# A change to a kernel

A Trainium2 kernel in Tile. Each change is traced through the code before it is run; then its result is given, and at the end why.

## The inputs

From the reference program:

~~~python
D_MODEL = 1024
BATCH = 1
SEQ = 256
DEPTH = 2
GRID_W = 64
CTX_LEN = 256
SSM_GROUP_CH = 16
SSM_GROUPS = 16
SSM_WIDTH = SSM_GROUPS * SSM_GROUP_CH
SSM_STATE = 64
DT_MIN = 0.001
DT_MAX = 0.1
FNET_GROUPS = 4
FNET_GROUP_CH = 64
FNET_WIDTH = FNET_GROUPS * FNET_GROUP_CH
NA_HEADS = 8
NA_HEAD_DIM = 64
NA_WIDTH = NA_HEADS * NA_HEAD_DIM
WIN_ROWS = 8
WIN_COLS = 16
ROPE_THETA = 10000.0
N_BRANCH = 3
D_FF = 2816
N_MOD = 9
LN_EPS = 1e-6
DN_ALPHA = (2 * DEPTH) ** 0.25
DN_BETA = (8 * DEPTH) ** -0.25
COL_SSM = 0
COL_K = COL_SSM + SSM_WIDTH
COL_V = COL_K + NA_WIDTH
COL_CTX_END = COL_V + NA_WIDTH
COL_FNET = COL_CTX_END
COL_Q = COL_FNET + FNET_WIDTH
COL_GATE = COL_Q + NA_WIDTH
W_IN = COL_GATE + N_BRANCH * D_MODEL
kernel_name = 'hybrid_s5_fnet_natten_macaron_deepnorm'
~~~

The reference program's inputs, by name, type and shape:

~~~text
x: float32 [1, 256, 1024]
c: float32 [1, 1024]
ctx: float32 [1, 256, 1024]
c_ctx: float32 [1024]
w_mod: float32 [2, 1024, 9216]
b_mod: float32 [2, 9216]
ln_g: float32 [2, 3, 1024]
ln_b: float32 [2, 3, 1024]
ffn_w_gate: float32 [2, 2, 1024, 2816]
ffn_w_up: float32 [2, 2, 1024, 2816]
ffn_w_down: float32 [2, 2, 2816, 1024]
w_in: float32 [2, 1024, 5120]
ssm_log_dt: float32 [2, 2, 16]
ssm_a_re: float32 [2, 2, 16, 64]
ssm_a_im: float32 [2, 2, 16, 64]
ssm_b_re: float32 [2, 2, 16, 64, 16]
ssm_b_im: float32 [2, 2, 16, 64, 16]
ssm_c_re: float32 [2, 2, 16, 16, 64]
ssm_c_im: float32 [2, 2, 16, 16, 64]
ssm_d: float32 [2, 256]
ssm_w_glu: float32 [2, 256, 256]
ssm_b_glu: float32 [2, 256]
na_rpb: float32 [2, 8, 15, 31]
w_br_ssm: float32 [2, 256, 1024]
w_br_fnet: float32 [2, 256, 1024]
w_br_na: float32 [2, 512, 1024]
w_out: float32 [2, 1024, 1024]
~~~

## The kernel

This version passes the check below. Parts that the changes do not touch are left out, as marked.

~~~python
from contextlib import ExitStack
import numpy as np
import concourse.bass as bass
import concourse.tile as tile
from concourse import mybir
from concourse.masks import make_identity
F32 = mybir.dt.float32
F32R = mybir.dt.float32r
I32 = mybir.dt.int32
AF = mybir.ActivationFunctionType
OP = mybir.AluOpType
D = 1024
DFF = 2816
NFF = DFF // 128
DEPTH = 2
KT = 8
LN_EPS = 1e-6
ALPHA = (2 * DEPTH) ** 0.25
TT_S = {0: 0, 1: 0, 2: 1, 3: 1}
Z_PR, Z_PI, Z_T, Z_F, Z_RHO, ZN = 0, 36, 72, 200, 208, 212
S_C, S_T, S_R, SN = 512, 1088, 1600, 1604
class Kernel:
    def __init__(self, tc, ctx, I, out):
        self.tc, self.nc, self.I, self.out = tc, tc.nc, I, out
        E = ctx.enter_context
        P = lambda **k: E(tc.tile_pool(**k))
        self.const = P(name="const", bufs=1)
        self.wraw = P(name="wraw", bufs=4)
        self.whl = P(name="whl", bufs=4)
        self.sm = P(name="sm", bufs=6)
        self.dram = P(name="dram", bufs=1, space=bass.MemoryType.DRAM)
    def early(self):
        return self.tc.high_priority(offset=self.tc.cur_priority - self.mark)
    def pool(self, es, name, side="left"):
        return es.enter_context(self.tc.tile_pool(name=name, bufs=1, reuse_waits="tile", side=side))
    def psum(self, es, **n):
        for k, b in n.items():
            setattr(self, "ps" + k, es.enter_context(self.tc.tile_pool(
                name="ps" + k, bufs=b, space=bass.MemoryType.PSUM, reuse_waits="tile",
                side="right" if k == "g" else "left")))
    def chunk(self, ap, n=2048, pool=None, bufs=None):
# ... lines 42 to 44 left out
        for o in range(0, n, 1024):
            m = min(1024, n - o)
            raw = self.wraw.tile([128, 1024], F32, name="raw", tag="raw")
            nc.sync.dma_start(raw[:, :m], ap[:, o:o + m])
            hi = pool.tile([128, 1024], F32R, name="whi", tag="whi", bufs=bufs)
            lo = pool.tile([128, 1024], F32R, name="wlo", tag="wlo", bufs=bufs)
            nc.scalar.copy(hi[:, :m], raw[:, :m])
            self.nlo += 1
            e = nc.gpsimd if self.pool_lo and self.nlo % self.pool_lo == 0 else nc.vector
            e.tensor_sub(lo[:, :m], raw[:, :m], hi[:, :m].bitcast(F32))
            res.append((hi, lo))
        return res
    def mm3(self, ps, a, b, start, stop):
        mm = self.nc.tensor.matmul
        mm(ps, a[0], b[0], start=start, stop=False)
        mm(ps, a[0], b[1], start=False, stop=False)
        mm(ps, a[1], b[0], start=False, stop=stop)
    def setup(self, pool):
        nc, I, C = self.nc, self.I, self.const
        self.h = C.tile([128, 4, D], F32, name="h")
        self.ident = C.tile([128, 128], F32, name="ident")
        make_identity(nc, self.ident)
        self.mhalf = C.tile([128, 1], F32, name="mhalf")
        nc.vector.memset(self.mhalf, -0.5)
        self.gates = {}
        cr = pool.tile([128, KT, 32], F32, name="cr")
        nc.sync.dma_start(cr, I["cT"])
        self.cT = C.tile([128, KT, 32], F32, name="cTs")
        nc.scalar.activation(self.cT, cr, AF.Silu)
        self.cb = C.tile([128, 2, D], F32, name="cb")
        self.bmT = C.tile([128, DEPTH, 72], F32, name="bmT")
        nc.sync.dma_start(self.bmT, I["b_modT"])
        self.modT = C.tile([128, 48, 2], F32, name="modT", bufs=2)
        self.modT = {0: self.modT}
        self.uhi = C.tile([128, KT, 512], F32R, name="uhi")
        self.ulo = C.tile([128, KT, 512], F32R, name="ulo")
# ... lines 81 to 85 left out
    def mod_chunk(self, l, n, pool=None, tag="d"):
        nc, I = self.nc, self.I
        if l not in self.modT:
            self.modT[l] = self.const.tile([128, 48, 2], F32, name="modT", tag="modT", bufs=2)
        psum = getattr(self, "ps" + tag)
        ps = psum.tile([128, 512], F32, name="pm", tag=tag)
        for r in range(2):
            src = I["w_mod"][l, n, r].rearrange("p q c -> p (q c)")
            if pool:
                w = pool.tile([128, 4, 512], F32, name="wm", tag="wm", bufs=4)
                nc.sync.dma_start(w.rearrange("p q c -> p (q c)"), src)
                w = [w[:, q] for q in range(4)]
            else:
                w = []
                for o in (0, 1024):
                    raw = self.wraw.tile([128, 1024], F32, name="raw", tag="raw")
                    nc.sync.dma_start(raw, src[:, o:o + 1024])
                    w += [raw[:, :512], raw[:, 512:]]
            for q in range(4):
                nc.tensor.matmul(ps[32 * q:32 * q + 32], self.cT[:, 4 * r + q], w[q], start=r == 0, stop=r == 1,
                                 tile_position=(0, 32 * q))
            if r == 0:
                yield
        sb = self.sm.tile([128, 512], F32, name="msb", tag="msb", bufs=1)
        nc.scalar.copy(sb, ps)
        yield
        pt = psum.tile([128, 4, 128], F32, name="pmt", tag=tag)
        for j in range(4):
            nc.tensor.transpose(pt[:, j], sb[:, 128 * j:128 * j + 128], self.ident)
        res = self.sm.tile([128, 2, 4], F32, name="mred", tag="mred", bufs=2)
        nc.vector.tensor_reduce(res, pt.rearrange("p j (q r) -> p r j q", q=4)[:, 0:2],
                                axis=mybir.AxisListType.X, op=OP.add)
        self.mod_out(l, n, res, psum, tag)
    def mod_out(self, l, n, res, psum, tag):
# ... lines 120 to 122 left out
        if i % 3 != 2:
            slot = 8 * (i - i // 3) + 4 * half
            V.scalar_tensor_tensor(self.modT[l][:, slot:slot + 4].rearrange("p b s -> p s b"), res,
                                   1.0 if i % 3 == 1 else 0.0, bias, op0=OP.add, op1=OP.add)
            return
        V.tensor_add(res, res, bias)
        pt = psum.tile([8, 128], F32, name="pgt", tag=tag)
        nc.tensor.transpose(pt, res.rearrange("p s b -> p (s b)"), self.ident)
        row = self.sm.tile([8, 128], F32, name="grw", tag="grw", bufs=1)
        V.tensor_scalar(row, pt, 1.0 if i == 5 else 0.5, None, op0=OP.mult)
        if (l, i) not in self.gdram:
            self.gdram[l, i] = self.dram.tile([2, D], F32, name=f"gd{l}{i}")
# ... lines 135 to 137 left out
    def mod_dve(self, l, n):
        nc, I = self.nc, self.I
        V = nc.vector
        if l not in self.modT:
            self.modT[l] = self.const.tile([128, 48, 2], F32, name="modT", tag="modT", bufs=2)
        res = self.sm.tile([128, 2, 2, 4], F32, name="mres", tag="mres", bufs=3)
        i, half = divmod(n, 2)
        for b in range(4):
            raw = self.wraw.tile([128, 1024], F32, name="raw", tag="raw")
            nc.sync.dma_start(raw, I["w_modT"][l, n, b])
            junk = self.psd.tile([128, 512], F32, name="pj", tag="d")
# ... lines 149 to 156 left out
    def bn(self, tt, ch):
        if ch == 0 or tt not in self.bst:
            self.bst[tt] = self.sm.tile([128, 2, 6], F32, name="bst", tag="bst")
        self.nc.vector.bn_stats(self.bst[tt][:, ch], self.h[:, tt, 512 * ch:512 * ch + 512])
    def rsqrt(self, var, scale):
        nc = self.nc
        v = self.sm.tile([128, 2], F32, name="nv", tag="nv")
        nc.vector.tensor_scalar(v[:, 0:1], var, scale, LN_EPS, op0=OP.mult, op1=OP.add)
        nc.gpsimd.tensor_tensor(v[:, 1:2], v[:, 0:1], self.mhalf, op=OP.pow)
        return v[:, 1:2]
    def row_stats(self, tt):
        mv = self.sm.tile([128, 2], F32, name="mv", tag="mv")
        self.nc.vector.bn_aggr(mv, self.bst.pop(tt))
        return mv[:, 0:1], self.rsqrt(mv[:, 1:2], 1.0)
    def normed(self, pool, tt, nmu, rs, bufs=2):
        nc = self.nc
        xn = pool.tile([128, D], F32, name="xn", tag="xn", bufs=bufs)
        nb = self.sm.tile([128, 1], F32, name="nb", tag="nb")
        nc.vector.tensor_mul(nb, nmu, rs)
        nc.scalar.activation(xn, self.h[:, tt], AF.Identity, bias=nb, scale=rs)
        return xn
    def modulate(self, pool, l, slot, tt, xn, gs=(0, 1), dve=0):
        nc = self.nc
        s = TT_S[tt]
        cs = slice(128 * tt, 128 * tt + 128)
        for g in gs:
            pt = self.psd.tile([128, 4, 128], F32, name="put", tag="d")
            for j in range(4):
                nc.tensor.transpose(pt[:, j], xn[:, 128 * (4 * g + j):128 * (4 * g + j) + 128], self.ident)
            v = pool.tile([128, 4, 128], F32, name="uv", tag="uv", bufs=2)
            for j in range(4):
# ... lines 188 to 194 left out
            ks = slice(4 * g, 4 * g + 4)
            nc.vector.tensor_copy(self.uhi[:, ks, cs], v)
            (nc.vector if dve else nc.gpsimd).tensor_sub(self.ulo[:, ks, cs], v, self.uhi[:, ks, cs].bitcast(F32))
    def load_gate(self, pool, l, gate, streams):
        nc, r = self.nc, {}
        for s in streams:
            t = pool.tile([128, D], F32, name=f"gbc{s}", tag=f"gbc{s}", bufs=1)
            nc.sync.dma_start(t, self.gdram[l, gate][s:s + 1, :].to_broadcast([128, D]))
            r[s] = t
        return r
    def load_norm(self, pool, l, i):
        nc, I, r = self.nc, self.I, {}
        r["g"] = pool.tile([128, D], F32, name="lng", tag="lng", bufs=1)
        nc.sync.dma_start(r["g"], I["ln_g"][l, i:i + 1].to_broadcast([128, D]))
        r["b"] = pool.tile([128, D], F32, name="lnb", tag="lnb", bufs=1)
        nc.sync.dma_start(r["b"], I["ln_b"][l, i:i + 1].to_broadcast([128, D]))
        return r
    def evac(self, pool, nrm, tt, ch, ps, first, final):
        nc = self.nc
        cs = slice(512 * ch, 512 * ch + 512)
        t = pool.tile([128, 512], F32, name="ev", tag="ev", bufs=2)
        nc.vector.tensor_mul(t, ps, nrm[TT_S[tt]][:, cs])
        hh = self.h[:, tt, cs]
        if first:
            nc.vector.scalar_tensor_tensor(hh, hh, ALPHA, t, op0=OP.mult, op1=OP.add)
        else:
            nc.vector.tensor_add(hh, hh, t)
        if final:
            self.bn(tt, ch)
    def boundary(self, pool, nrm, tt, nxt):
# ... lines 225 to 227 left out
        xn = pool.tile([128, D], F32, name="xn1", tag="xn", bufs=2)
        q = sm.tile([128, 3], F32, name="q", tag="q")
        nc.vector.scalar_tensor_tensor(xn, h, mu, nrm["g"], op0=OP.subtract, op1=OP.mult)
        nc.vector.scalar_tensor_tensor(h, xn, rs, nrm["b"], op0=OP.mult, op1=OP.add, accum_out=q[:, 0:1])
        if nxt is None:
            nc.sync.dma_start(self.out[128 * tt:128 * tt + 128], h)
            return
        nc.vector.tensor_scalar(q[:, 1:2], q[:, 0:1], -1.0 / D, None, op0=OP.mult)
        nc.scalar.activation(xn, h, AF.Square, bias=q[:, 1:2], accum_out=q[:, 2:3])
        self.modulate(pool, *nxt, tt, self.normed(pool, tt, q[:, 1:2], self.rsqrt(q[:, 2:3], 1.0 / D)))
    def ffn(self, l, f, tiles, nxt, mid, begun=None, post=()):
        tc, nc, I = self.tc, self.nc, self.I
        T = 128 * len(tiles)
        gate = 2 if f == 0 else 8
        with ExitStack() as es:
# ... lines 243 to 248 left out
            for fh in range(2):
# ... lines 250 to 252 left out
                def hook():
                    for steps, a, b in mid[fh]:
                        if a <= done[0] < b:
                            for i in range(len(steps) * (done[0] - a) // (b - a),
                                           len(steps) * (done[0] + 1 - a) // (b - a)):
                                steps[i]()
                    done[0] += 1
# ... lines 260 to 266 left out
                for m in range(n, 11):
                    W, PS = self.gate_load(l, f, [11 * fh + m])
# ... lines 269 to 276 left out
                for ch in range(2):
                    last = fh == 1 and ch == 1
                    ps = {t: (self.psg.tile([128, 512], F32, name="pd", tag="g") if last else
                              self.psd.tile([128, 512], F32, name="pd", tag="d")) for t in tiles}
                    ws = {}
                    def step(k, t):
                        i = tiles.index(t)
                        hi, lo = ws[k]
                        self.mm3(ps[t], (gt[k][:, 0, 128 * i:128 * i + 128], gt[k][:, 1, 128 * i:128 * i + 128]),
                                 (hi, lo), start=k == 0, stop=k == 10)
# ... lines 287 to 301 left out
                    for t in tiles:
                        for k in range(11):
                            step(k, t)
                        self.evac(pool, nrm, t, ch, ps[t], False, True)
                        if t < 2:
                            self.boundary(bp, nrm, t, nxt)
# ... lines 308 to 312 left out
    def gate_load(self, l, f, ms, outer=False):
        ap = self.I["w_gu"]
        W = {}
        for m, kh in [(m, kh) for kh in range(2) for m in ms] if outer else [(m, kh) for m in ms for kh in range(2)]:
            W[m - ms[0], kh] = lambda m=m, kh=kh: self.chunk(ap[l, f, m, :, 1024 * kh:1024 * kh + 1024], 1024)[0]
        PS = [[self.psg.tile([128, 512], F32, name="p" + x, tag="g") for x in "gu"] for m in ms]
        return (W if outer else {k: w() for k, w in W.items()}), PS
    def gate_mm(self, W, PS, a, b, hook=None, khs=(0, 1)):
        for c, kh in [(c, kh) for c in range(len(PS)) for kh in khs]:
            hi, lo = W[c, kh]
            for j in range(4):
                k = 4 * kh + j
                u = (self.uhi[:, k, a:b], self.ulo[:, k, a:b])
                for i in range(2):
                    o = 512 * i + 128 * j
                    self.mm3(PS[c][i][:, a:b], (hi[:, o:o + 128], lo[:, o:o + 128]), u, start=k == 0, stop=k == 7)
            if hook:
                hook()
    def gate_out(self, pool, PS, T):
        nc, gt = self.nc, []
        for pg, pu in PS:
            sg = pool.tile([128, 512], F32, name="sg", tag="sg", bufs=2)
            nc.scalar.activation(sg[:, :T], pg[:, :T], AF.Silu)
            nc.vector.tensor_mul(sg[:, :T], sg[:, :T], pu[:, :T])
            gg = pool.tile([128, 2, 512], F32R, name="gT", tag="gT", bufs=11)
            nc.scalar.copy(gg[:, 0, :T], sg[:, :T])
            nc.vector.tensor_sub(gg[:, 1, :T], sg[:, :T], gg[:, 0, :T].bitcast(F32))
            gt.append(gg)
        return gt
    def exp_acc(self, W, out, x):
        V = self.nc.vector
        MAGIC = 12582912.0
# ... lines 345 to 363 left out
    def sincos(self, W, sn, cs, x):
        V = self.nc.vector
        MAGIC = 12582912.0
# ... lines 367 to 379 left out
        for i in range(1, 15):
            fact.append(fact[-1] * i)
        a, b = W("ta"), W("tb")
        V.tensor_scalar(a, q, 1 / fact[13], None, op0=OP.mult)
# ... lines 384 to 393 left out
        V.tensor_mul(a, a, a)
        V.tensor_scalar(cs, a, -2.0, 1.0, op0=OP.mult, op1=OP.add)
    def zoh(self, pool):
        nc, I = self.nc, self.I
        V, G = nc.vector, nc.gpsimd
        self.zd = self.dram.tile([DEPTH, 8, 128, ZN], F32, name="zd")
        n = 32 * DEPTH
        def W(name, dt=F32, shape=(n,)):
            return pool.tile([128, *shape], dt, name=name, tag=name, bufs=1)
        prm = pool.tile([128, 3, n], F32, name="prm")
        nc.sync.dma_start(prm, I["ssm_a"])
        sgn = pool.tile([128, 1], F32, name="sgn")
        nc.sync.dma_start(sgn, I["sgn"])
        ldt, are, aim = prm[:, 0], prm[:, 1], prm[:, 2]
# ... lines 408 to 426 left out
        def cmul(outr, outi, ar, ai, br, bi, k):
            x = tmp[:, :k]
            b0 = lambda z: z[:, None, :].to_broadcast([128, k, n])
            G.tensor_mul(x, ai, b0(bi))
            G.tensor_mul(outr, ar, b0(br))
            G.tensor_sub(outr, outr, x)
            G.tensor_mul(x, ai, b0(br))
            G.tensor_mul(outi, ar, b0(bi))
            G.tensor_add(outi, outi, x)
# ... lines 436 to 442 left out
        T = {}
# ... lines 444 to 472 left out
        for i in range(2):
            G.tensor_mul(f[:, i], f[:, i], den)
        pk = W("pk", shape=(DEPTH, 8, ZN))
        for l in range(DEPTH):
            cols = slice(32 * l, 32 * l + 32)
            def put(off, src, signed, j=1, es=slice(0, 4)):
                o = pk[:, l, :, off:off + 4 * j].rearrange("p w (j e) -> p w j e", e=4)[:, :, :, es]
                z = src.rearrange("p j (w e) -> p w j e", e=4)[:, :, :, es]
                if signed:
                    G.tensor_scalar(o, z, sgn, None, op0=OP.mult)
                else:
                    G.tensor_copy(o, z)
# ... lines 485 to 492 left out
            put(Z_RHO, rho[:, None, cols], 0)
            nc.gpsimd.dma_start(self.zd[l].rearrange("u p z -> p u z"), pk[:, l])
    def ssm_params(self, l, units, stack):
        nc, I = self.nc, self.I
        q = {}
        def first():
            pool = q["pool"] = self.pool(stack, f"sp{l}")
            q["nsg"] = pool.tile([128, 1], F32, name="nsg")
            nc.sync.dma_start(q["nsg"], I["nsgn"])
            q["dd"] = pool.tile([16, 16, 16], F32, name="dd")
            dr = pool.tile([16, 16, 16], F32, name="dr", tag="kk", bufs=1)
            nc.sync.dma_start(dr.rearrange("p g c -> p (g c)"), I["ssm_d"][l:l + 1].to_broadcast([16, 256]))
            nc.gpsimd.tensor_mul(q["dd"], dr, self.ident[:16, None, :16].to_broadcast([16, 16, 16]))
        steps = [first]
        for i, u in enumerate(units):
            steps.append(lambda u=u: self.ssm_prep(l, q["pool"], u, q))
            if i:
                steps.append(lambda u=units[i - 1]: self.ssm_s1(l, q["pool"], u, q))
        return steps + [lambda: self.ssm_s1(l, q["pool"], units[-1], q)]
    def ssm_prep(self, l, pool, u, q):
        nc, I = self.nc, self.I
        G = nc.gpsimd
        T = lambda nm, shape, bufs=1: pool.tile(shape, F32, name=nm, tag=nm, bufs=bufs)
        prm = T("sprm", [128, 4, 4, 16])
        nc.gpsimd.dma_start(prm, I["ssm_bc"][l, u])
        Z = T("zk", [128, ZN])
# ... lines 519 to 553 left out
    def ssm_s1(self, l, pool, u, q):
        nc = self.nc
        st, bb, wbs, ca = q.pop(u)
        pt = self.psd.tile([128, 4, 128], F32, name="pst", tag="d")
        for c in range(4):
            nc.tensor.transpose(pt[:, c], wbs[:, c, c // 2:c // 2 + 8].rearrange("p s c -> p (s c)"), self.ident)
        nc.scalar.copy(st[:, :512], pt.rearrange("p c k -> p (c k)"))
        pk = self.psd.tile([16, 4, 8, 16], F32, name="psk", tag="d")
        for c in range(4):
            nc.tensor.matmul(pk[:, c], bb[:, 0, c], ca[:, c, c // 2:c // 2 + 8], start=True, stop=True)
        kk = pool.tile([16, 2, 15, 16], F32, name="kk", tag="kk", bufs=1)
        nc.scalar.copy(kk[:, :, 0:8], pk[:, 2:4])
        nc.scalar.copy(kk[:, :, 8:15], pk[:, 0:2, 1:8])
        nc.vector.tensor_add(kk[:, :, 7], kk[:, :, 7], pk[:, 0:2, 0])
        nc.vector.tensor_add(kk[:, :, 7], kk[:, :, 7], q["dd"][:, 2 * u:2 * u + 2])
        self.kd[l, u] = self.dram.tile([16, 2, 240], F32, name=f"kd{l}{u}")
        nc.gpsimd.dma_start(self.kd[l, u], kk.rearrange("p g b c -> p g (b c)"))
        self.sd[l, u] = self.dram.tile([128, SN], F32, name=f"sd{l}{u}")
        nc.scalar.dma_start(self.sd[l, u], st)
    def ssm_s2(self, l, pool, u, U):
        nc = self.nc
        V = nc.vector
        T = lambda nm, shape, bufs=1: pool.tile(shape, F32, name=nm, tag=nm, bufs=bufs)
# ... lines 577 to 579 left out
        base = self.kd[l, u][:]
        nc.sync.dma_start(mt, bass.AP(tensor=base.tensor, offset=base.offset,
                                      ap=[[16, 8], [480, 16], [240, 2], [1, 128]]))
        rho = T("rho", [128, 4, 64])
        nc.gpsimd.tensor_mul(rho, st[:, S_R:S_R + 4, None].to_broadcast([128, 4, 64]),
                             self.msk[:, None, :].to_broadcast([128, 4, 64]))
        H = T("H", [128, 4, 64], 2)
        nc.gpsimd.memset(H[:, 0:2, 32:33], 0.0)
        nc.gpsimd.memset(H[:, 2:4, 63:64], 0.0)
        pv = self.pss.tile([128, 4, 64], F32, name="psv", tag="s")
        for c in range(4):
            g = 2 * (u % 4) + c % 2
            rhs = U[:, g].rearrange("p (h n) -> p h n", h=2)[:, ::-1, :] if c < 2 else U[:, g, ::-1]
            nc.tensor.matmul(pv[:, c], st[:, 128 * c:128 * c + 128], rhs, start=True, stop=True)
        tc_, ts = (st[:, S_T + 256 * i:S_T + 256 * i + 256].rearrange("p (c n) -> p c n", c=4) for i in range(2))
        x1, x2, gs = T("x1", [128, 4, 64]), T("x2", [128, 4, 64]), T("gs", [128, 4, 64])
# ... lines 596 to 607 left out
        V.tensor_sub(H[:, 2:4, 62::-1], x1[:, 2:4, 0:63], x2[:, 2:4, 0:63])
        return st, mt, H, U
    def ssm_s3(self, u, q, yh, NR):
        nc = self.nc
        st, mt, H, U = q
        ca = st[:, S_C:S_C + 576].rearrange("p (c j k) -> p c j k", c=4, j=9)
        py = self.pss.tile([64, 2, 128], F32, name="psy", tag="s")
        for g in range(2):
            mm = nc.tensor.matmul
            mm(py[:NR, g], U[:, 2 * (u % 4) + g, :NR], mt[:, g], start=True, stop=False)
            mm(py[:NR, g], H[:, g, :NR], ca[:, g, 1:9], start=False, stop=False)
            mm(py[:NR, g], H[:, 2 + g, :NR], ca[:, 2 + g, 0:8], start=False, stop=True)
        for g in range(2):
            ch = 32 * (u % 4) + 16 * g
            nc.scalar.copy(yh[:NR, :, ch:ch + 16], py[:NR, g].rearrange("n (t c) -> n t c", t=8))
    def ssm_stream(self, l, pool, zt, yS, T):
        NR = T // 8
# ... lines 625 to 627 left out
        self.msk = pool.tile([128, 64], F32, name="msk")
# ... lines 629 to 631 left out
        def load(hf):
            zr = pool.tile([64, 8, 128], F32, name="zr", tag="ga", bufs=1)
            nc.sync.dma_start(zr, zv[:, :, 128 * hf:128 * hf + 128])
            Zs = pool.tile([64, 8, 8, 16], F32, name="Zs", tag="Zs", bufs=1)
            nc.scalar.copy(Zs, zr.rearrange("n s (g c) -> n g s c", g=8)[:, :, ::-1])
            yh[hf] = pool.tile([64, 8, 128], F32, name="yh", tag="yh", bufs=1)
            yield 1
            pu = self.pss.tile([128, 8, 64], F32, name="psu", tag="s")
            for g in range(8):
                nc.tensor.transpose(pu[:, g], Zs[:, g].rearrange("n s c -> n (s c)"), self.ident[:64, :64])
            U = pool.tile([128, 8, 64], F32, name="U", tag="U", bufs=2)
            nc.scalar.copy(U, pu)
            yield 1
            return U
        q = {}
        for hf in range(2):
            U = yield from load(hf)
# ... lines 649 to 654 left out
            self.ssm_s3(u, q.pop(u), yh[hf], NR)
            yield from self.ssm_half(l, pool, yh[hf], yS[:, hf, :T], NR)
        yield 1
        self.glu(l, pool, yS, T)
    def ssm_half(self, l, pool, yh, yg, NR):
        nc = self.nc
        x = yh[:NR].rearrange("n t c -> n (t c)")
        a = pool.tile([64, 1024], F32, name="ga", tag="ga", bufs=1)[:NR]
        nc.scalar.activation(a, x, AF.Square)
        nc.vector.tensor_scalar(a, a, 0.044715, 1.0, op0=OP.mult, op1=OP.add)
        nc.vector.tensor_mul(a, a, x)
        nc.scalar.activation(a, a, AF.Tanh, scale=0.7978845608028654)
        nc.vector.scalar_tensor_tensor(x, a, 1.0, x, op0=OP.add, op1=OP.mult)
        yield 1
        pt = self.pss.tile([128, 8, 64], F32, name="psyt", tag="s")
        for t in range(8):
            nc.tensor.transpose(pt[:, t, :NR], yh[:NR, t], self.ident[:NR, :NR])
        nc.scalar.activation(yg.rearrange("p (n t) -> p t n", t=8), pt[:, :, :NR], AF.Copy, scale=0.5)
    def glu(self, l, pool, yS, T):
        nc, I = self.nc, self.I
        w = pool.tile([128, 2, 256], F32, name="wglu", tag="p", bufs=3)
        nc.sync.dma_start(w, I["w_glu"][l])
        b = pool.tile([128, 2], F32, name="bglu")
        nc.sync.dma_start(b, I["b_glu"][l])
        nc.vector.tensor_scalar(b, b, 0.5, None, op0=OP.mult)
        pz = [self.pss.tile([128, 512], F32, name="psz", tag="s") for m in range(2)]
        for m in range(2):
            for k in range(2):
                nc.tensor.matmul(pz[m][:, :T], w[:, k, 128 * m:128 * m + 128], yS[:, k, :T],
                                 start=k == 0, stop=k == 1)
        for m in range(2):
            th = pool.tile([128, 512], F32, name="gth", tag="p", bufs=3)
            nc.scalar.activation(th[:, :T], pz[m][:, :T], AF.Tanh, bias=b[:, m:m + 1], scale=0.5)
            nc.vector.scalar_tensor_tensor(yS[:, m, :T], th[:, :T], 1.0, yS[:, m, :T], op0=OP.add, op1=OP.mult)
    def fnet(self, l, pool, zf, yF, T):
        nc, I = self.nc, self.I
        cs = pool.tile([128, 256], F32, name="dft64")
        nc.sync.dma_start(cs, I["dft64"])
        big = pool.tile([128, 2, 2, 256], F32, name="dft256", tag="PT", bufs=2)
        nc.sync.dma_start(big, I["dft256"])
        for s in range(T // 256):
            A = pool.tile([128, 2, 2, 2, 128], F32, name="fA", tag="PT", bufs=2)
            for t in range(2):
                pa = self.psa.tile([128, 2, 256], F32, name="psf", tag="a")
                for c in range(2):
                    o = 256 * s + 128 * t
                    nc.tensor.matmul(pa[:, c], zf[c][:, o:o + 128], cs, start=True, stop=True)
                nc.scalar.copy(A[:, t].rearrange("p c i k -> p (c i k)"), pa.rearrange("p c k -> p (c k)"))
            yield 1
            po = self.psa.tile([128, 2, 256], F32, name="pso", tag="a")
            for c in range(2):
                for i in range(4):
                    t, j = divmod(i, 2)
                    nc.tensor.matmul(po[:, c], A[:, t, c, j], big[:, t, j], start=i == 0, stop=i == 3)
            nc.scalar.activation(yF[:, :, 256 * s:256 * s + 256], po, AF.Copy, scale=1.0 / 128)
            yield 1
    def rope(self, pool, src, dst):
        nc = self.nc
        pp = self.psa.tile([128, 512], F32, name="psr", tag="a")
        nc.tensor.matmul(pp[:, :256], self.perm, src, start=True, stop=True)
        t = pool.tile([128, 256], F32, name="rt", tag="rt", bufs=1)
        nc.gpsimd.tensor_mul(t, src, self.rcos)
        nc.vector.tensor_mul(dst, pp[:, :256], self.rsin)
        nc.vector.tensor_add(dst, dst, t)
    def softmax_x(self, l, pool, h, qt, kr, qr):
        nc, I = self.nc, self.I
        V, sm = nc.vector, self.sm
        b = 64 * (h % 2)
        ps = self.psa.tile([128, 512], F32, name="pss_", tag="a")
        nc.tensor.matmul(ps, qr[b:b + 64, 128 * qt:128 * qt + 128], kr[b:b + 64], start=True, stop=True)
        bias = pool.tile([128, 256], F32, name="bias", tag="bias", bufs=3)
        nc.sync.dma_start(bias, I["na_bias"][l, h, qt])
        p = pool.tile([128, 512], F32, name="p", tag="p", bufs=3)
        q = sm.tile([128, 6], F32, name="aq", tag="aq")
# ... lines 729 to 736 left out
        V.tensor_scalar(p, p, q[:, 5:6], None, op0=OP.mult)
        return p
    def softmax_c(self, pool, h, kr, qr):
        nc, V = self.nc, self.nc.vector
        b = 64 * (h % 2)
        ps = self.psa.tile([128, 2, 256], F32, name="psc_", tag="a")
        for qt in range(2):
            o = 256 + 128 * qt
            nc.tensor.matmul(ps[:, qt], qr[b:b + 64, o:o + 128], kr[b:b + 64, 256:], start=True, stop=True)
        p = pool.tile([128, 512], F32, name="pc", tag="p", bufs=3)
        q = self.sm.tile([128, 6], F32, name="ac", tag="aq")
# ... lines 748 to 753 left out
        for qt in range(2):
            V.tensor_scalar(p[:, 256 * qt:256 * qt + 256], p[:, 256 * qt:256 * qt + 256], q[:, 4 + qt:5 + qt],
                            None, op0=OP.mult)
        return p
    def transpose_p(self, pool, p, dst):
        nc = self.nc
        pt = self.psa.tile([128, 4, 128], F32, name="ppt", tag="a")
        for i in range(4):
            nc.tensor.transpose(pt[:, i], p[:, 128 * i:128 * i + 128], self.ident)
        nc.scalar.copy(dst, pt)
    def attention(self, l, pool, pk, pq, v, yN, pair, T):
        nc = self.nc
        kx = pool.tile([128, 256], F32, name="kx", tag="kx", bufs=2)
        kr = pool.tile([128, 512], F32, name="kr", tag="kr", bufs=2)
        qr = pool.tile([128, 512], F32, name="qr", tag="qr", bufs=2)
        nc.scalar.copy(kx, pk[:, :256])
        nc.scalar.copy(kr[:, 256:], pk[:, 256:])
        qx = pool.tile([128, 256], F32, name="qx", tag="kx", bufs=2)
        nc.scalar.activation(qx, pq[:, :256], AF.Copy, scale=0.125)
        if T == 512:
            nc.scalar.activation(qr[:, 256:], pq[:, 256:], AF.Copy, scale=0.125)
        yield 1
        self.rope(pool, kx, kr[:, :256])
        self.rope(pool, qx, qr[:, :256])
        yield 1
        jobs = []
        for hh in range(2):
            jobs += [(hh, 0), (hh, 1)] + ([(hh, 2)] if T == 512 else [])
        PT, PC, P = {}, {}, {}
        def first(j):
            hh, i = jobs[j]
            h = 2 * pair + hh
            P[j] = self.softmax_x(l, pool, h, i, kr, qr) if i < 2 else self.softmax_c(pool, h, kr, qr)
        def second(j):
            hh, i = jobs[j]
            if i < 2:
                if i == 0:
                    PT[hh] = pool.tile([128, 4, 256], F32, name="PT", tag="PT", bufs=2)
                self.transpose_p(pool, P[j], PT[hh][:, :, 128 * i:128 * i + 128])
            else:
                PC[hh] = pool.tile([128, 2, 256], F32, name="PC", tag="PC", bufs=1)
                self.transpose_p(pool, P[j], PC[hh].rearrange("p k (q c) -> p q k c", q=2))
        po = {}
        def pv(hh):
            b, c = 64 * hh, 128 * pair + 64 * hh
            if not po:
                po[0] = self.psa.tile([128, 512], F32, name="po", tag="a")
            parts = [(0, PT[hh], 4)] + ([(256, PC[hh], 2)] if T == 512 else [])
            for o, q, n in parts:
                for k in range(n):
                    nc.tensor.matmul(po[0][b:b + 64, o:o + 256], v[:, 4 - n + k, c:c + 64], q[:, k],
                                     start=k == 0, stop=k == n - 1, tile_position=(0, b))
        first(0)
        for j in range(len(jobs)):
            yield 1
            if j + 1 < len(jobs):
                first(j + 1)
            second(j)
            if j == len(jobs) // 2 - 1:
                yield 1
                pv(0)
        yield 1
        pv(1)
        nc.scalar.copy(yN[:, pair, :T], po[0][:, :T])
    @staticmethod
    def interleave(main, sides):
        live = True
        while live or sides:
            if live:
                live = next(main, 0) is None
            for x in list(sides):
                x[0] -= 1
                if x[0] <= 0 or not live:
                    x[0] = next(x[1], 0)
                    if not x[0]:
                        sides.remove(x)
    def gate_cols(self, l, d, T, stationary):
        self.gates[d] = []
        for b in range(3):
            i, c = divmod(3 * d + b, 2)
            if i not in self.gw:
                self.gw = {i: self.chunk(self.I["w_in"][l, 8 + i])}
            ps = self.psg.tile([128, 512], F32, name="pgg", tag="g")
            self.gates[d].append(ps)
            yield from stationary(self.gw[i], c, T, ps)
    def mixer(self, l, tiles, nxt, fill=((), ())):
        nc, I = self.nc, self.I
        T = 128 * len(tiles)
        NR = T // 8
        W = lambda i: self.chunk(I["w_in"][l, i])
        def moving(ws, stores, tps):
            for tp in tps:
                for w, store in zip(ws, stores):
                    ps = self.psg.tile([128, 2, 256], F32, name="pgm", tag="g")
                    for t in range(2):
                        tt = 2 * tp + t
                        cs = slice(128 * tt, 128 * tt + 128)
                        for k in range(KT):
                            hi, lo = w[k // 4]
                            o = 256 * (k % 4)
                            self.mm3(ps[:, t], (self.uhi[:, k, cs], self.ulo[:, k, cs]),
                                     (hi[:, o:o + 256], lo[:, o:o + 256]), start=k == 0, stop=k == 7)
                        if t == 0:
                            yield
                    store(tp, ps)
                    yield
        def stationary(w, c, n, ps):
            for k in range(KT):
                hi, lo = w[k // 4]
                o = 256 * (k % 4) + 128 * c
                self.mm3(ps[:, :n], (hi[:, o:o + 128], lo[:, o:o + 128]),
                         (self.uhi[:, k, :n], self.ulo[:, k, :n]), start=k == 0, stop=k == 7)
                if k == 3 and n == 512:
                    yield
            yield
        with ExitStack() as eg:
# ... lines 870 to 872 left out
            yS = mo.tile([128, 2, 512], F32, name="yS")
            yF = mo.tile([128, 2, 512], F32, name="yF")
            yN = mo.tile([128, 4, 512], F32, name="yN")
            self.gates = {}
            with ExitStack() as es:
                pool = self.pool(es, f"m1{l}")
                self.psum(es, a=3, s=2)
                self.perm = pool.tile([128, 128], F32, name="perm")
                nc.sync.dma_start(self.perm, I["perm"])
                self.rcos = pool.tile([128, 256], F32, name="rcos")
                nc.sync.dma_start(self.rcos, I["rcos"])
                self.rsin = pool.tile([128, 256], F32, name="rsin")
                nc.sync.dma_start(self.rsin, I["rsin"])
                zt = self.dram.tile([512, 256], F32, name=f"zt{l}")
                v = pool.tile([128, 4, 512], F32, name="v")
                sides = []
                def store_z(tp, ps):
                    z = pool.tile([128, 2, 256], F32, name="zs", tag="zs", bufs=1)
                    nc.scalar.copy(z, ps)
                    nc.scalar.dma_start(zt[256 * tp:256 * tp + 256].rearrange("(t p) c -> p t c", p=128), z)
                def store_v(i):
                    return lambda tp, ps: nc.vector.tensor_copy(
                        v[:, 2 * tp:2 * tp + 2, 256 * i:256 * i + 256], ps)
                def main():
                    ws = [W(0), W(2)]
                    sides.append([0, self.ssm_stream(l, pool, zt, yS, T)])
                    with self.early():
                        for _ in moving(ws, (store_z, store_v(0)), (0,)):
                            pass
                    yield
                    yield from moving(ws, (store_z, store_v(0)), (1,))
                    w = W(1)
                    zf = []
                    for c in range(2):
                        ps = self.psg.tile([128, 512], F32, name="pgf", tag="g")
                        yield from stationary(w, c, T, ps)
                        zf.append(pool.tile([128, 512], F32, name="zf", tag="kr", bufs=2))
                        nc.scalar.copy(zf[c][:, :T], ps[:, :T])
                    sides.append([1, self.fnet(l, pool, zf, yF, T)])
                    yield from moving([W(3)], [store_v(1)], (0, 1))
                    for pair in range(4):
                        w = W(4 + pair)
                        pk = self.psg.tile([128, 512], F32, name="pgk", tag="g")
                        yield from stationary(w, 0, 512, pk)
                        pq = self.psg.tile([128, 512], F32, name="pgq", tag="g")
                        yield from stationary(w, 1, T, pq)
                        sides.append([1, self.attention(l, pool, pk, pq, v, yN, pair, T)])
                    yield from self.gate_cols(l, 0, T, stationary)
                    sides.append([1, filler()])
                def filler():
                    for step in self.mods(1, fill[0], "s"):
                        step()
                        yield 1
                self.interleave(main(), sides)
            with ExitStack() as es:
                outer = self.pool(es, f"m2{l}")
                yT = outer.tile([128, 2, KT, 512], F32R, name="yT")
                with ExitStack() as e2:
                    self.psum(e2, d=5)
                    self.merge(l, self.pool(e2, f"m3{l}"), (yS, yF, yN), yT, T, stationary)
                eo.close()
                with ExitStack() as e2:
                    pool = self.pool(e2, f"m4{l}")
                    nrm = self.load_gate(pool, l, 5, sorted({TT_S[t] for t in tiles}))
                    nrm |= self.load_norm(pool, l, 1)
                    self.psum(e2, d=3, o=2)
                    w = [[x for i in range(2) for x in self.chunk(I["w_out"][l, ch, i], 2048, *((pool, 4) if ch else ()))] for ch in range(2)]
                    for t in tiles:
                        ts = slice(128 * t, 128 * t + 128)
                        for ch in range(2):
                            ps = (self.psg if ch else self.pso).tile([128, 512], F32, name="pd", tag="go"[1 - ch])
                            for k in range(KT):
                                hi, lo = w[ch][k // 2]
                                o = 512 * (k % 2)
                                self.mm3(ps, (yT[:, 0, k, ts], yT[:, 1, k, ts]),
                                         (hi[:, o:o + 512], lo[:, o:o + 512]), start=k == 0, stop=k == 7)
                            self.evac(pool, nrm, t, ch, ps, True, True)
                        if t < 2:
                            self.boundary(pool, nrm, t, nxt)
# ... lines 952 to 956 left out
    def merge(self, l, pool, ys, yT, T, stationary):
        nc, I = self.nc, self.I
        yS, yF, yN = ys
        bh = pool.tile([128, 2, 8, 512], F32R, name="bh")
        wb = self.chunk(I["w_br"][l, 0])
        for j in range(8):
            src = (yS[:, j] if j < 2 else yF[:, j - 2] if j < 4 else yN[:, j - 4])[:, :T]
            sc = 0.5 if j < 2 else 1.0
            nc.scalar.activation(bh[:, 0, j, :T], src, AF.Copy, scale=sc)
# ... lines 966 to 968 left out
        for d in range(KT):
            if d % 2 == 0 and d:
                wb = self.chunk(I["w_br"][l, d // 2])
            th = pool.tile([128, 3, 512], F32, name="th", tag="th", bufs=1)
            for b, ps in enumerate(self.gates.pop(d)):
                nc.scalar.activation(th[:, b, :T], ps[:, :T], AF.Tanh, scale=0.5)
            if d + 1 < KT:
                for _ in self.gate_cols(l, d + 1, T, stationary):
                    pass
            y = pool.tile([128, 512], F32, name="ym", tag="ym", bufs=1)
            t = pool.tile([128, 512], F32, name="yt", tag="yt", bufs=1)
            for b, (j0, j1) in enumerate(spans):
                ps = self.psd.tile([128, 512], F32, name="pdb", tag="d")
# ... lines 982 to 993 left out
    def mods(self, l, ns, tag="d"):
        return self.steps([self.mod_chunk(l, n, None, tag) for n in ns], 3)
    @staticmethod
    def steps(gens, n):
        return [lambda g=g: next(g, None) for g in gens for i in range(n)]
    def run(self):
        nc = self.nc
        with ExitStack() as ep:
            self.psum(ep, g=4, d=4)
            with ExitStack() as es:
                pool = self.pool(es, "in")
                self.setup(pool)
                def mod(n):
                    for _ in self.mod_chunk(0, n, pool):
                        pass
                def norm(t):
                    nc.sync.dma_start(self.h[:, t], self.I["hx"][:, t])
                    self.bn(t, 0)
                    self.bn(t, 1)
                    mu, rs = self.row_stats(t)
                    nmu = self.sm.tile([128, 1], F32, name="nmu", tag="nmu")
                    nc.vector.tensor_scalar(nmu, mu, -1.0, None, op0=OP.mult)
                    return self.normed(pool, t, nmu, rs, 4)
                mod(0)
                xn = [norm(0), norm(1)]
# ... lines 1019 to 1022 left out
                mod(1)
                for t in range(2, 4):
                    self.modulate(pool, 0, 0, t, xn[t], (0,), 2)
                mod(3)
                W, PS = self.gate_load(0, 0, range(2), True)
                V = {(c, 0): W[c, 0]() for c in range(2)}
                V |= {(c, 1): W[c, 1]() for c in range(2)}
                self.gate_mm(V, PS, 0, 256, None, (0,))
                for t in range(2):
                    self.modulate(pool, 0, 0, t, xn[t], (1,), 2)
                self.gate_mm(V, PS, 0, 256, None, (1,))
                for t in range(2, 4):
                    self.modulate(pool, 0, 0, t, xn[t], (1,), 2)
                self.gate_mm(V, PS, 256, 512)
                for i, n in enumerate(("c", "c_ctx")):
                    nc.sync.dma_start(self.cb[:, i], self.I[n].to_broadcast([128, D]))
                nc.scalar.activation(self.cb, self.cb, AF.Silu)
                self.zoh(self.pool(es, "zoh", "right"))
            al = [0, 1, 2, 3]
            M = lambda l, a, b: self.steps([self.mod_dve(l, n) for n in range(a, b)], 4)
            def mid(es):
                sp = self.ssm_params(0, range(8), es)
                return ([(M(0, 4, 9), 4, 22), (sp[:3], 18, 22)],
                        [(M(0, 9, 16), 0, 22), (sp[3:], 0, 22)])
            self.ffn(0, 0, al, (0, 2), mid, PS)
        self.mixer(0, al, (0, 4), (range(3), ()))
        def mid(es):
            sp = self.ssm_params(1, range(8), es)
            return [(M(0, 16, 18), 4, 22), (M(1, 3, 4), 4, 22), (sp[:8], 4, 22)], [(M(1, 4, 7), 0, 22), (sp[8:], 0, 22)]
        self.ffn(0, 1, al, (1, 0), mid)
        self.ffn(1, 0, al, (1, 2), lambda es: ([(M(1, 7, 13), 4, 22)], [(M(1, 13, 18), 0, 22)]))
        self.mixer(1, al[:2], (1, 4), (range(18, 18), range(18, 18)))
        self.ffn(1, 1, al[:2], None, lambda es: ([], []))
def host(inp):
    f = lambda n: np.asarray(inp[n])
    c = np.ascontiguousarray
    A = {}
    hx = np.concatenate([f("x")[0], f("ctx")[0]], 0)
    A["hx"] = c(hx.reshape(4, 128, D).transpose(1, 0, 2))
    cT = np.zeros((128, KT, 32), np.float32)
    cT[:, :, 0] = f("c")[0].reshape(KT, 128).T
    cT[:, :, 1] = f("c_ctx").reshape(KT, 128).T
    A["cT"] = cT
    A["w_mod"] = c(f("w_mod").reshape(DEPTH, 2, 4, 128, 18, 512).transpose(0, 4, 1, 3, 2, 5))
    A["w_modT"] = c(f("w_mod").reshape(DEPTH, D, 18, 4, 128).transpose(0, 2, 3, 4, 1))
    A["c"], A["c_ctx"] = c(f("c").reshape(1, D)), c(f("c_ctx").reshape(1, D))
    A["b_mod"] = c(f("b_mod"))
    A["b_modT"] = c(f("b_mod").reshape(DEPTH, 72, 128).transpose(2, 0, 1))
    A["ln_g"], A["ln_b"] = c(f("ln_g")), c(f("ln_b"))
    gu = np.stack([f("ffn_w_gate"), f("ffn_w_up")], 2)
    gu = gu.reshape(DEPTH, 2, 2, 2, 4, 128, NFF, 128)
    A["w_gu"] = c(gu.transpose(0, 1, 6, 5, 3, 2, 4, 7)).reshape(DEPTH, 2, NFF, 128, 2048)
    dn = f("ffn_w_down").reshape(DEPTH, 2, 2, 11, 128, 2, 512)
    A["w_dn"] = c(dn.transpose(0, 1, 2, 5, 4, 3, 6))
    w = f("w_in")
    cols = [np.arange(0, 256), np.arange(1280, 1536), np.arange(768, 1024), np.arange(1024, 1280)]
    for p in range(4):
        cols.append(np.concatenate([256 + 128 * p + np.arange(128), 1536 + 128 * p + np.arange(128)]))
    gates = [2048 + b * D + d * 128 + np.arange(128) for d in range(KT) for b in range(3)]
    cols += [np.concatenate(gates[2 * i:2 * i + 2]) for i in range(12)]
    def stat(m):
        n = m.shape[2] // 256
        return c(m.reshape(DEPTH, KT, 128, n, 256).transpose(0, 3, 2, 1, 4)).reshape(DEPTH, n, 128, 2048)
    A["w_in"] = stat(w[:, :, np.concatenate(cols)])
    A["w_br"] = stat(np.concatenate([f("w_br_ssm"), f("w_br_fnet"), f("w_br_na")], 1))
# ... lines 1088 to 1092 left out
    def cols32(m):
        m = m.reshape(DEPTH, 2, 8, 2, *m.shape[3:])
        return np.swapaxes(m, 1, 2).reshape(DEPTH, 32, *m.shape[4:])
    a = [np.broadcast_to(cols32(f("ssm_log_dt"))[:, :, None], (DEPTH, 32, 64)), cols32(f("ssm_a_re")),
         cols32(f("ssm_a_im"))]
# ... lines 1098 to 1132 left out
    A["na_bias"] = c(bias.reshape(DEPTH, 8, 2, 128, 256))
    return A
def kernel(**inputs):
    import concourse.bacc as bacc
    from concourse.bass_utils import run_bass_kernel_spmd
    nc = bacc.Bacc("TRN2", target_bir_lowering=False, num_devices=1)
    arrays = host(inputs)
    I = {n: nc.dram_tensor("in_" + n, a.shape, mybir.dt.from_np(a.dtype), kind="ExternalInput").ap()
         for n, a in arrays.items()}
    out = nc.dram_tensor("out_h", (256, D), F32, kind="ExternalOutput").ap()
    with tile.TileContext(nc) as tc, ExitStack() as ctx:
        Kernel(tc, ctx, I, out).run()
    r = run_bass_kernel_spmd(nc, [{"in_" + n: a for n, a in arrays.items()}], core_ids=[0])
    return np.asarray(r.results[0]["out_h"]).reshape(1, 256, D)
~~~

## The check

Each version is built for the chip and then run in the instruction-level simulator with its race detector on. The run must end, and the outputs must be finite and agree with the reference within bounds. A version can fail by a data race, a semaphore race, a deadlock, NaN or inf, wrong values, a read of memory that it has not written, or a refusal by the build. The simulator fills memory that was never written with NaN and refuses most reads of bytes that still belong to an earlier tile. Tile gives a tile its slot at its first write; tiles of one tag take their slots in the order in which the code first writes them, while other ready work may be reordered; a deadlock over slots is found when the kernel is built.

## Change 1, to the kernel above

~~~diff
--- before.py
+++ after.py
@@ -686,7 +686,7 @@
             th = pool.tile([128, 512], F32, name="gth", tag="p", bufs=3)
             nc.scalar.activation(th[:, :T], pz[m][:, :T], AF.Tanh, bias=b[:, m:m + 1], scale=0.5)
             nc.vector.scalar_tensor_tensor(yS[:, m, :T], th[:, :T], 1.0, yS[:, m, :T], op0=OP.add, op1=OP.mult)
-    def fnet(self, l, pool, zf, yF, T):
+    def fnet(self, l, pool, yF, T):
         nc, I = self.nc, self.I
         cs = pool.tile([128, 256], F32, name="dft64")
         nc.sync.dma_start(cs, I["dft64"])
@@ -698,7 +698,7 @@
                 pa = self.psa.tile([128, 2, 256], F32, name="psf", tag="a")
                 for c in range(2):
                     o = 256 * s + 128 * t
-                    nc.tensor.matmul(pa[:, c], zf[c][:, o:o + 128], cs, start=True, stop=True)
+                    nc.tensor.matmul(pa[:, c], yF[:, c, o:o + 128], cs, start=True, stop=True)
                 nc.scalar.copy(A[:, t].rearrange("p c i k -> p (c i k)"), pa.rearrange("p c k -> p (c k)"))
             yield 1
             po = self.psa.tile([128, 2, 256], F32, name="pso", tag="a")
@@ -901,16 +901,21 @@
                             pass
                     yield
                     yield from moving(ws, (store_z, store_v(0)), (1,))
+                    for pair in range(0, 0):
+                        w = W(4 + pair)
+                        pk = self.psg.tile([128, 512], F32, name="pgk", tag="g")
+                        yield from stationary(w, 0, 512, pk)
+                        pq = self.psg.tile([128, 512], F32, name="pgq", tag="g")
+                        yield from stationary(w, 1, T, pq)
+                        sides.append([1, self.attention(l, pool, pk, pq, v, yN, pair, T)])
+                    yield from moving([W(3)], [store_v(1)], (0, 1))
                     w = W(1)
-                    zf = []
                     for c in range(2):
                         ps = self.psg.tile([128, 512], F32, name="pgf", tag="g")
                         yield from stationary(w, c, T, ps)
-                        zf.append(pool.tile([128, 512], F32, name="zf", tag="kr", bufs=2))
-                        nc.scalar.copy(zf[c][:, :T], ps[:, :T])
-                    sides.append([1, self.fnet(l, pool, zf, yF, T)])
-                    yield from moving([W(3)], [store_v(1)], (0, 1))
-                    for pair in range(4):
+                        nc.scalar.copy(yF[:, c, :T], ps[:, :T])
+                    sides.append([1, self.fnet(l, pool, yF, T)])
+                    for pair in range(0, 4):
                         w = W(4 + pair)
                         pk = self.psg.tile([128, 512], F32, name="pgk", tag="g")
                         yield from stationary(w, 0, 512, pk)
@@ -1045,10 +1050,10 @@
                 return ([(M(0, 4, 9), 4, 22), (sp[:3], 18, 22)],
                         [(M(0, 9, 16), 0, 22), (sp[3:], 0, 22)])
             self.ffn(0, 0, al, (0, 2), mid, PS)
-        self.mixer(0, al, (0, 4), (range(3), ()))
+        self.mixer(0, al, (0, 4), (range(0), ()))
         def mid(es):
             sp = self.ssm_params(1, range(8), es)
-            return [(M(0, 16, 18), 4, 22), (M(1, 3, 4), 4, 22), (sp[:8], 4, 22)], [(M(1, 4, 7), 0, 22), (sp[8:], 0, 22)]
+            return [(M(0, 16, 18), 4, 22), (M(1, 0, 4), 4, 22), (sp[:8], 4, 22)], [(M(1, 4, 7), 0, 22), (sp[8:], 0, 22)]
         self.ffn(0, 1, al, (1, 0), mid)
         self.ffn(1, 0, al, (1, 2), lambda es: ([(M(1, 7, 13), 4, 22)], [(M(1, 13, 18), 0, 22)]))
         self.mixer(1, al[:2], (1, 4), (range(18, 18), range(18, 18)))
~~~

### Trace

1. The diff, hunk by hunk.
 - `fnet` signature: `zf` is dropped, leaving `fnet(self, l, pool, yF, T)`.
 - First matmul in `fnet`: the stationary operand becomes `yF[:, c, o:o + 128]`, so `yF` is both input and output. PSUM tag "a" and SBUF tag "PT" are as before.
 - `mixer` `main()`: a loop `for pair in range(0, 0)` is added. `moving([W(3)], ...)` moves ahead of `W(1)`. The two `zf` tiles on tag "kr" go, and their copies land in `yF[:, c, :T]`. `fnet` is appended later, just before the pairs. Tags touched in order include "raw", "whi"/"wlo", "g".
 - `run`: the fill of mixer 0 shrinks from `range(3)` to `range(0)`; `M(1, 3, 4)` becomes `M(1, 0, 4)` in `ffn(0, 1)`. This touches `modT[1]` and tags "mres", "raw", "d" and, through the removed fill, "s", "msb", "mred".

2. In-place `yF`. It is `[128, 2, 512]` F32, and `yF[:, c, :T]` is the same shape as the old `zf[c][:, :T]`, so the operand is F32 in SBUF on 128 partitions, as legal for TensorE as before. Does an output overwrite an input that is still wanted? With T=512, s=0: t=0 reads columns 0–127 and t=1 reads 128–255, for c=0 and 1, each into a `pa` copied to `A`. Only then does `nc.scalar.activation(yF[:, :, 256 * s:256 * s + 256], po, ...)` write columns 0–255. s=1 reads 256–511, which the s=0 write does not touch, then writes them. The write depends on `po`, which depends on `A`, which depends on all four reads; the read-then-write pair on `yF` is also tracked per access. With T=256 only s=0 runs. Every input column is consumed before its overwrite.

3. Who writes `yF` first? `nc.scalar.copy(yF[:, c, :T], ps[:, :T])` for c=0, 1, in `main()`, before `sides.append([1, self.fnet(l, pool, yF, T)])`. A generator body does not run until its first `next`, so both copies are emitted first. `fnet` reads columns up to T only, all written. In mixer 1 the tile is fresh and only 0–255 are written; `merge` reads `yF[:, j - 2]` cut to `[:, :T]`, the same span. No unwritten byte is read.

4. Order of `W(3)` and `W(1)`. `W(0)` and `W(2)` make two (hi, lo) pairs each, filling the 4 slots of `whl`. `moving(ws, ..., (1,))` finishes using them before `W(3)` is evaluated. `W(3)` then takes two slots, `W(1)` two, `W(4)` evicts `W(3)` whose last matmul is already emitted, and `W(5)` evicts `W(1)` likewise. For tag "g" (4 slots): two `pgm` of `W(3)`, each read by `store_v(1)`, then two `pgf`, each copied in `main()`, then `pgk`, `pgq`. Each slot's readers are emitted before the tile that replaces it. The chain has no backward edge.

5. `v` columns: `store_v(1)` writes 256–511, read by `pv` for pairs 2 and 3 (c from 256). It is still emitted before any pair, now even earlier.

6. Tag "PT" has `bufs=2` and is shared by `big`, `A` and attention's `PT`. `fnet` holds `big` to its end, so could an attention `PT` take the other slot between `A` of s=0 and `A` of s=1? Count the ticks in mixer 0. Pair 0 yields 4 times: `stationary` with n=512 yields at k=3 and at the end, for `pk` and for `pq`. `fnet` enters with x[0]=1, so it runs one step at each tick:
 - tick 1: `big`, `A` for s=0;
 - tick 2: `po` and the write for s=0;
 - tick 3: `A` for s=1;
 - tick 4: `po` and the write for s=1, then `yield 1`.
 
 Attention 0 is appended after tick 4 and first runs at tick 5, where `fnet` only returns. Its first `PT` is in `second(0)`, later still. So "PT" is first written in the order `big`, `A`, `A`, `PT`, as before.

7. Mixer 1, T=256: `pk` is called with 512 (2 yields), `pq` with 256 (1 yield), 3 ticks. `fnet` has one s: tick 1 `A`, tick 2 output, tick 3 return. It also ends before attention 0. Tag "a" (3 slots) therefore sees `psf`, `psf`, `pso` before any attention tile, and no `po` of an attention is open meanwhile.

8. Other sides. The main ticks between the start of `ssm_stream` and pair 0 are the same blocks in another order: 4 for `W(3)` plus those of `pgf`. So the ssm steps meet the attention steps at the same ticks as before, and the sharing of tag "p" between `glu` and softmax does not shift. Tag "kr" loses its two `zf` users and keeps attention's `[128, 512]` tile, so the slot size stands.

9. The dead loop runs zero times. `filler()` with `range(0)` gives an empty list from `self.mods`; the `next(x[1], 0)` in `interleave` returns 0 and the entry is removed. Mixer 0 therefore no longer computes layer 1's chunks 0, 1, 2.

10. Are those chunks produced in time elsewhere? `M(1, 0, 4)` makes generators `mod_dve(1, 0..3)`, 16 steps over hooks 4–21 of `mid[0]`. `gate_mm` calls the hook once per (c, kh); in the half that runs `mid[0]` here that is 9×2=18 calls, done=4 to 21. At done=4 the range is 0 to 16·1//18=0; at done=12, 16·8//18=7 to 16·9//18=8; at done=21, 16·17//18=15 to 16. All 16 run. The consumer is `self.boundary(bp, nrm, t, nxt)` with nxt=(1, 0), in the down projection of fh=1. Emission precedes it by a whole half.

11. `modT[1]` creation: formerly the guard in `mod_chunk` made it. `mod_dve` has the identical guard `if l not in self.modT:` with tag "modT", `bufs=2`. Layer 0's tile holds one slot, so the second is free. `mod_out` for n=0, 1 (i=0) and n=2, 3 (i=1) goes through `if i % 3 != 2`, writing slots 0, 4, 8, 12, each 4 wide: no collision and no gap for shift and scale.

12. Data for the new calls: `A["w_modT"]` is laid out (DEPTH, 18, 4, 128, D), so `[1, 0..2, b]` exists; `cb` is in the const pool and was filled in `run`. The tail of `mod_dve` is left out; it already serves shifts (n=6, 7) and scales (n=3, 8) by the same index arithmetic.

13. Slots during `ffn(0, 1)`: `M(0, 16, 18)` and `M(1, 0, 4)` each advance one generator at a time, so at most two `mres` tiles are live out of 3, the same count as with `M(1, 3, 4)`. "raw" tiles are loaded within a step; the lines that read them are left out, but more repetitions add no longer lifetime.

14. Weighing: the change moves work without leaving a consumer ahead of its producer. The riskiest new access is `fnet`'s write of `yF` over its own input, closed by the per-s column ranges and the chain `yF` to `pa` to `A` to `po`. The second risk, "PT" sharing with attention 0, closes on the tick count 4 against 4. The forecast is that the build succeeds and the outputs agree with the reference.

Verdict before the run: it passes the check (chance of passing: 90 in 100).

### Result

The version passed the check.

## Why change 1 passed

A near version deadlocked:

~~~text
DeadlockException: Deadlock detected!
Tile ppt_5653 (needed by I-5654, InstMatmult from kernel.py::762) is waiting for a slot of tag 'a' of pool 'psa' (bufs=3); all of that tag's slots are held by po_5487, psf_5632, psf_5636.
Tile fA_5631 (needed by I-5635, InstTensorCopy from kernel.py::702) is waiting for a slot of tag 'PT' of pool 'm10' (bufs=2); all of that tag's slots are held by PT_5558, dft256_5629.
Tile whi_5913 (needed by I-5915, InstTensorCopy from kernel.py::51) is waiting for a slot of tag 'whi' (without tag= or offset=, a tile's tag is its name) of pool 'whl' (bufs=4); all of that tag's slots are held by whi_5773, whi_5779, whi_5856, whi_5862.
[cut]
~~~

From that version to this one:

~~~diff
--- before.py
+++ after.py
@@ -902,5 +902,5 @@
                     yield
                     yield from moving(ws, (store_z, store_v(0)), (1,))
-                    for pair in range(0, 1):
+                    for pair in range(0, 0):
                         w = W(4 + pair)
                         pk = self.psg.tile([128, 512], F32, name="pgk", tag="g")
@@ -910,5 +910,11 @@
                         sides.append([1, self.attention(l, pool, pk, pq, v, yN, pair, T)])
                     yield from moving([W(3)], [store_v(1)], (0, 1))
-                    for pair in range(1, 4):
+                    w = W(1)
+                    for c in range(2):
+                        ps = self.psg.tile([128, 512], F32, name="pgf", tag="g")
+                        yield from stationary(w, c, T, ps)
+                        nc.scalar.copy(yF[:, c, :T], ps[:, :T])
+                    sides.append([1, self.fnet(l, pool, yF, T)])
+                    for pair in range(0, 4):
                         w = W(4 + pair)
                         pk = self.psg.tile([128, 512], F32, name="pgk", tag="g")
@@ -917,10 +923,4 @@
                         yield from stationary(w, 1, T, pq)
                         sides.append([1, self.attention(l, pool, pk, pq, v, yN, pair, T)])
-                    w = W(1)
-                    for c in range(2):
-                        ps = self.psg.tile([128, 512], F32, name="pgf", tag="g")
-                        yield from stationary(w, c, T, ps)
-                        nc.scalar.copy(yF[:, c, :T], ps[:, :T])
-                    sides.append([1, self.fnet(l, pool, yF, T)])
                     yield from self.gate_cols(l, 0, T, stationary)
                     sides.append([1, filler()])
~~~

The easiest place to break is the sharing of tags "PT" (`bufs=2`) and "a" (`a=3`) between `fnet` and `attention`. Here `sides.append([1, self.fnet(l, pool, yF, T)])` stands before `for pair in range(0, 4):`. In mixer 0, pair 0's two `stationary` calls give four ticks, in which `fnet` emits all its tiles; in mixer 1 three ticks cover its two working steps. So `big`, each `A`, `psf` and `pso` are emitted before the first attention.

In the near version `fnet` was appended after the pairs. Its message shows two waits of a cycle between tag "a" of pool `psa` and tag "PT" of pool `m10` (mixer 0): `ppt_5653` waits for "a", held by `po_5487` and two `psf` tiles. The `psf` tiles wait to be copied into `fA_5631`, which needs a "PT" slot held by `PT_5558` and `dft256_5629`. `PT_5558` and `po_5487` are likely held by attentions whose transposes still need "a"; the message does not name the pairs. The `whi` wait is likely a consequence.

The rule, from the message and Tile's slot behaviour: a slot returns only when its tile's readers are done, so two interleaved users of two tags must not each hold the slots that the other waits for. The build found that cycle, so no program was run.

Overwriting `yF` in place is safe because `po` reads `A`, which was copied from both `pa` tiles of the same columns.

On a chip. No chip run of this version is shown, and a pass in the simulator leaves that open.

The trace in hindsight. The forecast was right. Steps 6 and 7 decided it: recounted, `fnet` has four working ticks against pair 0's four, and two against three in mixer 1.

Step 4 is false in "For tag "g" (4 slots)": `g=4` belongs to the pool in `run`; beside `self.psum(es, a=3, s=2)`, eight banks leave at most three, and the mixer's own line is left out. Its emission-order argument still holds with three.

Steps 10, 12 and 13 rested on left-out lines of `ffn` and `mod_dve`. The result settles these for this version: the chunks reach `modT[1]` in time, and the extra "raw" loads build.

To carry over. When a side generator moves relative to others that share its tags, count the ticks it needs against the ticks before the next sharer starts, and check that no two sharers each hold the slots that the other waits for.
